# A change to a kernel

A Trainium2 kernel in raw Bass. Each change is traced through the code before it is run; then its result is given, and at the end why.

## The inputs

From the reference program:

~~~python
D_MODEL = 1024
BATCH = 1
SEQ = 256
DEPTH = 1
HEAD_DIM = 64
N_HEADS_MIX = 8
BRANCH_WIDTH = N_HEADS_MIX * HEAD_DIM
N_BRANCHES = 3
IDX_HEADS = 16
IDX_DIM = 64
TOPK_MAX = 256
Q_BLOCK = 128
D_FF = 4 * D_MODEL
LN_EPS = 1e-5
DEEPNORM_ALPHA = (2.0 * DEPTH) ** 0.25
DEEPNORM_BETA = (8.0 * DEPTH) ** -0.25
FORGET_BIAS_MEAN = 3.0
IN_SIZES = (
    BRANCH_WIDTH, BRANCH_WIDTH, BRANCH_WIDTH,
    IDX_HEADS * IDX_DIM, IDX_DIM, IDX_HEADS,
    BRANCH_WIDTH, BRANCH_WIDTH, BRANCH_WIDTH,
    N_HEADS_MIX,
    BRANCH_WIDTH, BRANCH_WIDTH, BRANCH_WIDTH,
    N_BRANCHES * D_MODEL,
)
V_SECTIONS = (2, 8, 12)
IN_COLS = sum(IN_SIZES)
CHUNK = 64
EPS = 1e-6
HG_HEADS = 8
HG_DK = 128
HG_DV = D_MODEL // HG_HEADS
HG_WIDTH_K = HG_HEADS * HG_DK
HG_WIDTH_V = HG_HEADS * HG_DV
GDN_QK_HEADS = 8
GDN_V_HEADS = 16
GDN_DK = 128
GDN_DV = 128
GDN_WIDTH_K = GDN_QK_HEADS * GDN_DK
GDN_WIDTH_V = GDN_V_HEADS * GDN_DV
CONV_K = 4
D_FF_2 = 2816
IN_WIDTH = sum(IN_SIZES_2)
def setup_inputs(seed=0):
    out = dict(first_inputs(seed))
    for name, value in second_inputs(seed + 1).items():
        if name != "x":
            out[name + "_2"] = value
    return out
def setup_inputs(seed=0):
    import zlib
    import numpy as np
    out = dict(_drawn_inputs(seed))
    spreads = {}
    factors = {'b_forget': 59.528,
     'hgrn_lb_logits_2': 3.314,
     'hgrn_out_norm_2': 4.25,
     'gdn_out_norm_2': 3.673,
     'ffn2_norm_2': 3.152}
    for name, (base, spread) in spreads.items():
        noise = np.random.default_rng([zlib.crc32(name.encode()), seed]).standard_normal(out[name].shape)
        drawn = base * np.exp(spread * noise) if base else spread * noise
        out[name] = __import__('jax').numpy.asarray(drawn.astype(out[name].dtype))
    for name, factor in factors.items():
        out[name] = (out[name] * factor).astype(out[name].dtype)
    return out
~~~

## The kernel

This version passes the check below. Parts that the changes do not touch are left out, as marked.

~~~python
from contextlib import ExitStack
import concourse.bass as bass
from concourse import mybir
ALU = mybir.AluOpType
ACT = mybir.ActivationFunctionType
AX_X = mybir.AxisListType.X
F32 = mybir.dt.float32
F32R = mybir.dt.float32r
I32 = mybir.dt.int32
ds = bass.ds
P = 128
T = 256
# ... lines 13 to 26 left out
RING = 3
# ... lines 28 to 45 left out
SECTIONS = (("small", 1), ("qi", 4), ("va", 2), ("gates", 4), ("pairs", 6 * PAIRS), ("branch", 6),
            ("wout", 4), ("ff", 32), ("ffn1", 33), ("ba", 1), ("heads", 48), ("yh", 4), ("yg", 8),
            ("wout2", 4), ("ffn2", 33))
FIRST = {name: sum(n for _, n in SECTIONS[:i]) for i, (name, _) in enumerate(SECTIONS)}
# ... lines 50 to 65 left out
def emit(nc, ctx, a, out):
# ... lines 67 to 307 left out
    def _(sp):
# ... lines 309 to 348 left out
        c0 = FIRST["pairs"]
# ... lines 350 to 354 left out
        c0 = FIRST["branch"]
# ... lines 356 to 379 left out
        c0 = FIRST["ff"]
# ... lines 381 to 409 left out
        c0 = FIRST["heads"]
# ... lines 411 to 416 left out
        for n in range(4):
            c = FIRST["yh"] + n
# ... lines 419 to 499 left out
    def _(act):
# ... lines 501 to 555 left out
        c0 = FIRST["pairs"]
# ... lines 557 to 594 left out
        c0 = FIRST["branch"]
# ... lines 596 to 604 left out
        c0 = FIRST["wout"]
# ... lines 606 to 631 left out
        c0 = FIRST["ff"]
# ... lines 633 to 700 left out
        c0 = FIRST["ffn1"]
# ... lines 702 to 720 left out
        c0 = FIRST["heads"]
        def head(i, gemm, main):
# ... lines 723 to 729 left out
            def raw_copy(j):
                if not gemm:
                    return
                chunk_done(j)
                nc.scalar.activation(raw[:, 2 * j:2 * j + 2, 4:4 + T], G[:, 1 - j, :].rearrange("p (n t) -> p n t", n=2),
                                     ACT.Copy).then_inc(evac[1 - j], 1)
                settle()
# ... lines 737 to 772 left out
            def o_hi(n, k0, k1):
                if n == 1:
                    act.wait_ge(gemm_done, FIRST["yh"])
# ... lines 776 to 788 left out
                                         ACT.Copy).then_inc(yy_ready, 1)
            def y_diagonal():
                if not main:
                    return
                for side in range(2):
                    half = slice(HD * side, HD * side + HD)
                    for e in range(2):
                        ins = nc.scalar.activation(yi[half, :, e, half], M[HD * e:HD * e + HD, 5, 0:T].rearrange(
                            "p (i c) -> p i c", i=TT)[:, :, half], ACT.Copy)
                ins.then_inc(yy_ready, 1)
            def token_rstd(out_, o, total, rstd, scale):
                n = o.shape[1]
                for x in range(n):
                    nc.scalar.activation(out_[:, x, :], o[:, x, :], ACT.Square, scale=scale, accum_out=total[:, x:x + 1])
                settle()
                nc.scalar.activation(rstd, total, ACT.Ln, scale=1.0 / P, bias=eps[:, 1:2])
                settle()
                return nc.scalar.activation(rstd, rstd, ACT.Exp, scale=-0.5)
            if main:
                z_copy(1)
                y_copy(0)
            if not gemm:
                o_hi(1, 0, 4)
            if main:
                act.wait_ge(gemm_done, c0 + i * 6)
                nc.scalar.activation(tok[:, 1, :], M[:, 0, :], ACT.Copy).then_inc(tok_ready, 1)
            if main and gemm:
                act_split(c0 + 5 + RING - 6)
            if main:
                compact(1)
                z_copy(2)
                y_copy(1)
                level_exp(3)
            if not gemm:
                split_half(FIRST["yh"] + 2, 0)
            compact(2)
            z_copy(3)
            y_copy(2)
            if main:
                level_exp(4)
            split_j(0)
            if not gemm:
                o_hi(2, 4, GH - 1)
            compact(3)
            z_copy(4)
            y_copy(3)
            if not gemm:
                split_half(FIRST["yh"] + 2, 1)
            if main:
                level_exp(5)
            raw_copy(0)
            if main:
# ... lines 841 to 849 stand in the diff
            if main:
                level_exp(8)
            split_j(1)
            compact(5)
            z_copy(6)
            y_copy(5)
            y_diagonal()
            if main:
                act.wait_ge(evac[1], EV_HEADS[1] + 3 + (i - 1) * 3)
                nc.scalar.activation(tok[:, :, P:512], tok[:, :, P:512], ACT.Silu)
                own = gates2[:, ds(i - 1, 1), :, :].rearrange("p n b t -> p (n b t)")
                nc.scalar.activation(own, own, ACT.Tanh, scale=0.5).then_inc(gate2_tanh, 1)
                act.wait_ge(wl_ready, i * 8)
            if gemm:
                act.wait_ge(conv_ready, i + 1)
                nc.scalar.activation(acc, acc, ACT.Silu)
                chunk_done(2)
                nc.scalar.activation(hq, G[:, 1, 0:T], ACT.Silu)
            log_exp_set()
            if gemm:
                settle()
                nc.scalar.activation(eh, G[:, 1, T:2 * T], ACT.Exp, scale=-1.0).then_inc(evac[1], 1)
                nc.scalar.activation(eg[:, 0:2 * T], acc[:, 0:2, :].rearrange("p n t -> p (n t)"), ACT.Square).then_inc(sq_ready, 1)
            if main:
                act.wait_ge(hpv_done, i)
                token_rstd(hrs.rearrange("p (i c) -> p i c", i=TT), M[:, 1, 0:T].rearrange("p (i c) -> p i c", i=TT),
                           h_sum, h_rstd, QSCALE).then_inc(hrs_ready, 1)
            split_j(2)
            if gemm:
                act.wait_ge(ss_done, i + 1)
                nc.scalar.activation(eg[:, 2 * T:4 * T], M[:, 2, :], ACT.Ln, bias=eps[:, 1:2])
                settle()
                nc.scalar.activation(eg[:, 2 * T:4 * T], eg[:, 2 * T:4 * T], ACT.Exp, scale=-0.5).then_inc(rs_ready, 1)
            if not gemm:
                act.wait_ge(hss_done, GH)
                nc.scalar.activation(xa_hi[:, GH - 1, :], M[:, 1, T:2 * T], ACT.Copy, scale=vec[:, V_HN:V_HN + 1]
                                     ).then_inc(ohh_ready, 1)
            if gemm:
                if main:
                    act.wait_ge(hss_done, i)
                    nc.scalar.activation(o_h[:, ds(i - 1, 1), :].rearrange("p n t -> p (n t)"), M[:, 1, T:2 * T], ACT.Copy,
                                         scale=vec[:, V_HN:V_HN + 1]).then_inc(hfin, 1)
            if main:
                act.wait_ge(go_done, i)
                token_rstd(zi.rearrange("p i e c -> p (i e) c"), M[:, 5, :].rearrange("p (x c) -> p x c", c=P), o_sum, o_rstd,
                           1.0).then_inc(grs_ready, 1)
            split_j(3)
            if gemm:
                act.wait_ge(vt_done, i + 1)
                nc.scalar.activation(vsd, M[:, 2, :].rearrange("p (i e c) -> p i e c", i=TT, e=2), ACT.Copy).then_inc(v_ready, 1)
                act.wait_ge(lt_pre, i + 1)
                nc.scalar.activation(lt, lt, ACT.Exp).then_inc(lt_ready, 1)
# ... lines 902 to 910 left out
            if not gemm:
                split(FIRST["yh"] + RING)
            if not gemm:
                split(FIRST["yh"] + 1 + RING)
# ... lines 915 to 937 left out
        for c in range(FIRST["yh"] + 2, FIRST["wout2"] - 4):
# ... lines 939 to 943 left out
        c0 = FIRST["wout2"]
# ... lines 945 to 957 left out
    def _(dve):
# ... lines 959 to 963 left out
        def w_low(base, i=0, step=0):
            slot, c = base % RING, base + i * step
            if isinstance(c, int) and c >= CHUNKS:
                return
            dve.wait_ge(hi_ready, c + 1)
            low_of(w_lo[:, slot, :], w_raw[:, slot, :], w_hi[:, slot, :]).then_inc(lo_ready, 1)
        def w_low_half(base, h, i=0, step=0):
            slot = base % RING
            dve.wait_ge(hi_ready, base + i * step + 1)
            part = slice(CHUNK // 2 * h, CHUNK // 2 * (h + 1))
            ins = low_of(w_lo[:, slot, part], w_raw[:, slot, part], w_hi[:, slot, part])
            if h == 1:
                ins.then_inc(lo_ready, 1)
# ... lines 977 to 993 left out
        w_low(1)
        w_low(2)
# ... lines 996 to 998 left out
        w_low(3)
# ... lines 1000 to 1028 left out
        w_low(4)
        qi_copy(1)
        w_low(5)
# ... lines 1032 to 1035 left out
        w_low(6)
        add_scores(1)
        qi_copy(3)
        w_low(7)
        add_scores(2)
        va_copy(0)
        w_low(8)
        add_scores(3)
        va_copy(1)
        w_low(9)
# ... lines 1046 to 1049 left out
        for r in range(TOPK // 8):
            if r in (1, 4, 7):
                w_low(10 + (r - 1) // 3)
# ... lines 1053 to 1063 left out
        c0 = FIRST["pairs"]
        w_low(13)
# ... lines 1066 to 1090 left out
        with dve.Fori(0, PAIRS) as p:
# ... lines 1092 to 1094 left out
            w_low(c0 + 0 + RING, p, 6)
# ... lines 1096 to 1099 left out
            w_low(c0 + 1 + RING, p, 6)
# ... lines 1101 to 1112 left out
            w_low(c0 + 2 + RING, p, 6)
# ... lines 1114 to 1119 left out
            w_low(c0 + 3 + RING, p, 6)
# ... lines 1121 to 1131 left out
            w_low(c0 + 4 + RING, p, 6)
            o_low(2, 4, p)
            o_low(0, 0, p)
            w_low(c0 + 5 + RING, p, 6)
            o_low(1, 2, p)
        settle()
        c0 = FIRST["branch"]
        with dve.Fori(0, 2) as half:
            for i in range(3):
# ... lines 1141 to 1155 left out
                w_low(c0 + i + RING, half, 3)
# ... lines 1157 to 1203 left out
        c0 = FIRST["wout"]
        for c in range(c0, c0 + 2):
            w_low(c + RING)
        layer_norm(1, FIRST["ff"])
        x_low(1)
        w_low(c0 + 2 + RING)
        w_low(c0 + 3 + RING)
# ... lines 1211 to 1239 left out
        c0 = FIRST["ff"]
        ff_square(c0, 0)
        w_low(c0 + RING)
        for g in range(1, FF_STEPS):
            c = c0 + 2 * g - 1
            if g < FF_STEPS - 3:
                w_low(c + RING)
            ff_square(c, g)
            if g >= FF_STEPS - 3:
                w_low(c + RING)
            if g < FF_STEPS - 1:
                w_low(c + 1 + RING)
# ... lines 1252 to 1273 left out
        def ffn(c0, h0):
# ... lines 1275 to 1290 left out
            def steps(i):
                for u in range(2):
                    c = c0 + 2 + 3 * u
                    for n in range(2):
                        hidden(c + n, i, 6, n, (1 + u) % 2 * 2 + n, h0 + 2 + 2 * u + n + i * 4,
                               isinstance(i, int) and u == 1 and n == 1)
                        w_low(c + n + RING, i, 6)
                    if not (isinstance(i, int) and u == 1):
                        w_low(c + 2 + RING, i, 6)
            for n in range(2):
                hidden(c0 + n, 0, 0, n, n, h0 + n, n == 0)
                w_low(c0 + n + RING)
# ... lines 1303 to 1309 left out
        c0 = FIRST["ff"]
        w_low(c0 + 30 + RING)
        w_low(c0 + 31 + RING)
        c0 = FIRST["ffn1"]
        ffn(c0, H_FFN1)
        sum_and_norm(3, c0 + 33, 0.5, 4, gain_mix, lambda: w_low_half(c0 + 31 + RING, 0))
        x_low(3)
        w_low_half(c0 + 31 + RING, 1)
        w_low(c0 + 32 + RING)
# ... lines 1319 to 1330 left out
        w_low(FIRST["ba"] + RING)
        dve.wait_ge(ab_done, 1)
        v.tensor_copy(abx, M[:, 5, 0:4 * VH].rearrange("p (i h) -> p i h", i=TT))
        settle()
        v.tensor_tensor(abx[:, :, 0:VH], abx[:, :, 0:VH], ab2[:, 1, :].unsqueeze(1).to_broadcast([P, TT, VH]), ALU.add)
        v.memset(raw[:, :, 0:4], 0.0)
        v.drain().then_inc(ab_ready, 1)
        dve.wait_ge(abln_ready, 1)
        v.scalar_tensor_tensor(out=gdec, in0=abx[:, :, 0:VH], scalar=0.0, in1=abn, op0=ALU.max, op1=ALU.add)
        plus_one_inverse(beta)
        v.scalar_tensor_tensor(out=gdec, in0=gdec, scalar=-1.0, in1=ab2[:, 0, :].unsqueeze(1).to_broadcast([P, TT, VH]),
                               op0=ALU.mult, op1=ALU.mult).then_inc(g_ready, 1)
        for n, sign in ((0, 1.0), (1, -1.0)):
            v.tensor_scalar(betas[:, :, n, :, :].rearrange("p h i e -> p i h e"),
                            beta.rearrange("p i (h e) -> p i h e", e=2), sign, None, ALU.mult)
        v.memset(zd, 0.0)
        settle()
        dve.wait_ge(built, BUILT_ALL)
        c0 = FIRST["heads"]
        def gain_low(dst, src, gain, hi):
            return v.scalar_tensor_tensor(out=dst, in0=src, scalar=vec[:, gain:gain + 1], in1=hi.bitcast(F32),
                                          op0=ALU.mult, op1=ALU.subtract)
        def hgrn_gate(i):
            dve.wait_ge(hrs_ready, i)
            for b in range(TT):
                ins = v.scalar_tensor_tensor(out=hrs[:, P * b:P * b + P], in0=M[:, 1, P * b:P * b + P],
                                             scalar=h_rstd[:, b:b + 1], in1=hsg[:, b, :], op0=ALU.mult, op1=ALU.mult)
            ins.then_inc(hsq_ready, 1)
        def delta_gate(i):
            dve.wait_ge(grs_ready, i)
            for b in range(TT):
                for e in range(2):
                    x, at = 2 * b + e, T + P * e
                    ins = v.scalar_tensor_tensor(out=zi[:, b, e, :], in0=M[:, 5, P * x:P * x + P], scalar=o_rstd[:, x:x + 1],
                                                 in1=tok[:, b, at:at + P], op0=ALU.mult, op1=ALU.mult)
            ins.then_inc(gsq_ready, 1)
        def delta_out_low(i):
            dve.wait_ge(ogh_ready, i)
            gain_low(xb_lo[:, ds(i * 2 - 2, 2), :].rearrange("p k t -> p (k t)"), M[:, 4, :], V_GN,
                     xb_hi[:, ds(i * 2 - 2, 2), :].rearrange("p k t -> p (k t)")).then_inc(ogl_ready, 1)
        def m4(b):
            return M[:, b, :].rearrange("p (i e c) -> p i e c", i=TT, e=2)
        def head(i, gemm, main):
            def tap(j, n0):
                if not gemm:
                    return
                if j == 1:
                    dve.wait_ge(tap_ready, 1 + n0 // 2 + i * 2)
                for n in range(n0, n0 + 2):
                    ins = v.scalar_tensor_tensor(out=acc[:, n, :], in0=raw[:, n, 1 + j:1 + j + T], scalar=cwt[:, j, n:n + 1],
                                                 in1=acc[:, n, :], op0=ALU.mult, op1=ALU.add)
                if n0 == 2 and j == CONV - 1:
                    ins.then_inc(conv_ready, 1)
# ... lines 1384 to 1392 stand in the diff
                if l == 8:
                    v.tensor_tensor(dd[:, 0, 0:P], hb[:, 0:P], hb[:, P - 1:P].to_broadcast([P, P]), ALU.subtract
                                    ).then_inc(dd_ready, 1)
                    return
                sz = 1 << (l - 1)
                blocks = hb.rearrange("p (n s) -> p n s", s=2 * sz)
                v.tensor_tensor(dd[:, l % 2, :].rearrange("p (n s) -> p n s", s=2 * sz), blocks,
                                blocks[:, :, sz - 1:sz].to_broadcast([P, P // sz, 2 * sz]), ALU.subtract).then_inc(dd_ready, 1)
            def decayed(l):
                if not main:
                    return
                dve.wait_ge(lev_exp, l + (i - 1) * 8)
                sz = 1 << (l - 1)
                if l == 8:
                    v.tensor_tensor(kqd[:, 0, 0:P], hk[:, 0:P], dd[:, 0, 0:P], ALU.mult)
                    v.tensor_tensor(kqd[:, 0, P:T], hq[:, P:T], dd[:, 0, P:T], ALU.mult).then_inc(wl_ready, 1)
                    return
                k_l, q_l, d_k, d_q = (crossed(ap[:, at:], P, l - 1) for ap, at in (
                    (hk, 0), (hq, sz), (dd[:, l % 2, :], 0), (dd[:, l % 2, :], sz)))
                v.tensor_tensor(crossed(kqd[:, l % 2, :], P, l - 1), k_l, d_k, ALU.mult)
                v.tensor_tensor(crossed(kqd[:, l % 2, P + sz:], -P, l - 1), q_l, d_q, ALU.mult).then_inc(wl_ready, 1)
            def scored(l):
                if not main:
                    return
                dve.wait_ge(lev_done, l + 1 + (i - 1) * 9)
                ps = M[:, 2 - 2 * (l % 2), 0:P] if 0 < l < 8 else M[:, 1 if l == 0 else 0, 0:T]
                both_b = [P, 2, P]
                if l == 0:
                    v.tensor_tensor(sct[:, 0:T].rearrange("p (i c) -> p i c", i=2), ps.rearrange("p (i c) -> p i c", i=2),
                                    ident[:].unsqueeze(1).to_broadcast(both_b), ALU.mult).then_inc(sc_used, 1)
                elif l == 8:
                    v.tensor_copy(sct[:, P:3 * P], ps).then_inc(sc_used, 1)
                else:
                    dve.sem_inc(waited, 1)
                    sz = 1 << (l - 1)
                    v.copy_predicated(crossed(sct[:, sz:], P - sz, l - 1),
                                      crossed(lmask[:, l - 1, sz:].bitcast(I32), LEVELS * P - sz, l - 1),
                                      crossed(ps[:, sz:], -sz, l - 1)).then_inc(sc_used, 1)
                settle()
            def inverse(l):
                if not main:
                    return
                sz = 1 << l
                shape = [P, 4, HD // sz, sz]
                if l < LEVELS - 1:
                    dve.wait_ge(ww_done, l + (i - 1) * 5)
                    dve.sem_inc(waited, 1)
                    v.copy_predicated(halved4(xi, l, 0), halved(lmask_t[:, l, :].bitcast(I32), l, 0).unsqueeze(1).to_broadcast(shape),
                                      packed(M[:, 4, 0:T], l).rearrange("p (x n) s -> p x n s", x=4)).then_inc(xx_ready, 1)
                else:
                    dve.wait_ge(wt_done, i)
                    for e in range(2):
                        ins = v.tensor_copy(yi[0:HD, :, e, HD:P],
                                            M[HD * e:HD * e + HD, 4, 0:P].rearrange("p (i c) -> p i c", i=TT))
                    ins.then_inc(yy_ready, 1)
            def o_low(k, k0, k1):
                dve.wait_ge(ohh_ready, k)
                low_of(xa_lo[:, k0:k1, :], o_h[:, k0:k1, :], xa_hi[:, k0:k1, :]).then_inc(ohl_ready, 1)
            def gam_copy():
                v.tensor_copy(gst.rearrange("p i e -> p (i e)"), gams[:, ds(i, 1), :, :].rearrange("p h i e -> p (h i e)")
                              ).then_inc(gbc_ready, 1)
            decayed(1)
            decayed(2)
            if main and gemm:
                w_low_half(c0 + 4 + RING - 6, 0, i, 6)
            inverse(1)
            if not gemm:
                o_low(1, 0, 4)
            if main and gemm:
# ... lines 1462 to 1469 stand in the diff
            decayed(3)
            scored(2)
            middle(5)
            decayed(4)
            if gemm:
                v.tensor_copy(cwt.rearrange("p j n -> p (j n)"), conv[:, ds(i, 1), :, :].rearrange("p h j n -> p (h j n)"))
# ... lines 1476 to 1507 stand in the diff
            if not main:
                dve.wait_ge(gsum_done, 1)
                sums = M[:, 4, 0:3 * VH].rearrange("p (i h e) -> p i h e", i=3, e=2)
                v.tensor_copy(gams[:, :, 0:2, :].rearrange("p h i e -> p i h e"), sums[:, 0:2])
                settle()
                v.tensor_tensor(gams[:, :, 2, :], gams[:, :, 0, :], sums[:, 2], ALU.subtract)
# ... lines 1514 to 1527 stand in the diff
                dve.wait_ge(cross_done, i)
                v.tensor_tensor(r1, vsd[:, 1, :, :], M[:, 4, 0:2 * P].rearrange("p (e c) -> p e c", e=2), ALU.subtract
# ... lines 1530 to 1539 stand in the diff
                    ins = v.tensor_scalar(vn1[:, e, :], M[:, 3, T + P * e:T + P * e + P], bst[:, 1, e:e + 1], None, ALU.mult)
                ins.then_inc(vn1_ready, 1)
# ... lines 1542 to 1555 stand in the diff
                settle()
            if main and gemm:
                delta_gate(i)
            if gemm:
                dve.wait_ge(gam_done, i + 1)
                for e in range(2):
                    for (b, col, sc) in ((0, 0, gst[:, 0, e:e + 1]), (1, 1, gst[:, 2, e:e + 1]), (2, 1, gst[:, 1, e:e + 1])):
                        ins = v.tensor_scalar(lt[:, e, P * b:P * b + P], m4(3)[:, col, e, :], sc, 0.0, ALU.subtract, ALU.min)
                ins.then_inc(lt_pre, 1)
                v.tensor_copy(yi, ident[:].unsqueeze(1).unsqueeze(1).to_broadcast([P, TT, 2, P]))
                w_low_half(c0 + 3 + RING, 0, i, 6)
                dve.wait_ge(lt_ready, i + 1)
                diag = lt.rearrange("p e (b c) -> p e b c", b=3)[:, :, 0:3:2, :]
                v.tensor_tensor(diag, diag, tri[:].unsqueeze(1).unsqueeze(1).to_broadcast([P, 2, 2, P]), ALU.mult)
                dve.wait_ge(lnf_ready, i + 1)
                for b in range(TT):
                    v.tensor_tensor_scan(hb[:, P * b:P * b + P], ones[:], hf[:, P * b:P * b + P], 0.0, ALU.mult, ALU.add)
                v.scalar_tensor_tensor(out=hk, in0=eh, scalar=lb1[:, ds(i, 1)], in1=hr,
                                       op0=ALU.mult, op1=ALU.mult).then_inc(qk_ready, 1)
                settle()
                dve.wait_ge(kq_done, i + 1)
                kk = M[:, 2, 0:3 * P].rearrange("p (b c) -> p b c", b=3)
                for e in range(2):
                    for b in range(TT):
                        v.scalar_tensor_tensor(out=nt[:, b, e, :], in0=kk[:, 2 * b, :], scalar=nbst[:, b, e:e + 1],
                                               in1=lt[:, e, 2 * P * b:2 * P * b + P], op0=ALU.mult, op1=ALU.mult)
                settle()
                v.copy_predicated(yi, lmask[:, 0, :].bitcast(I32).unsqueeze(1).unsqueeze(1).to_broadcast([P, TT, 2, P]), nt)
                v.drain().then_inc(y0_ready, 1)
                if main:
                    delta_out_low(i)
                middle(1)
                middle(2)
                v.tensor_tensor(mt, kk[:, 1, :].unsqueeze(1).to_broadcast([P, 2, P]), lt[:, :, P:T], ALU.mult)
                settle()
                for e in range(2):
                    ins = v.scalar_tensor_tensor(out=lt[:, e, :], in0=M[:, 3, 0:3 * P], scalar=QSCALE, in1=lt[:, e, :],
                                                 op0=ALU.mult, op1=ALU.mult)
                ins.then_inc(lt2_ready, 1)
                dve.wait_ge(tok_done, i + 1)
                v.tensor_copy(tok[:, 0, :], G[:, 1, :]).then_inc(evac[1], 1)
                w_low_half(c0 + 3 + RING, 1, i, 6)
            settle()
        head(0, True, False)
        with dve.Fori(1, GH) as i:
            head(i, True, True)
        head(GH, False, True)
        def sum_low(u):
            dve.wait_ge(ymh_ready, u + 1)
            low_of(xa_lo[:, 2 * u:2 * u + 2, :], o_h[:, 2 * u:2 * u + 2, :], xa_hi[:, 2 * u:2 * u + 2, :]).then_inc(yml_ready, 1)
        dve.wait_ge(gate2_tanh, GH)
        for n in range(4):
            dve.wait_ge(gemm_done, FIRST["yh"] + n + 1)
# ... lines 1609 to 1615 left out
            w_low(FIRST["yh"] + n + RING)
        for n in range(8):
# ... lines 1618 to 1625 left out
            w_low(FIRST["yg"] + n + RING)
            settle()
        sum_low(3)
        c0 = FIRST["wout2"]
        for c in range(c0, c0 + 2):
            w_low(c + RING)
# ... lines 1632 to 1634 left out
        for c in range(c0 + 2, c0 + 4):
            w_low(c + RING)
# ... lines 1637 to 1639 left out
    def _(pe):
# ... lines 1641 to 1803 left out
        c0 = FIRST["pairs"]
# ... lines 1805 to 1871 left out
        c0 = FIRST["branch"]
# ... lines 1873 to 1887 left out
        c0 = FIRST["wout"]
# ... lines 1889 to 1902 left out
        c0 = FIRST["ff"]
# ... lines 1904 to 1960 left out
        normed(tmp, 4, (0, 2))
        c = FIRST["ba"]
        weights_ready(c)
        pe.wait_ge(evac[0], EV_BA)
        first_gemm(c % RING, G[:, 0, :], 3, 1)
        def ab_turned():
            pe.wait_ge(ab_copied, 1)
            for i in range(TT):
                at = 2 * VH * i
                ins = nc.tensor.transpose(M[:, 5, at:at + 2 * VH], ab_t[0:2 * VH, P * i:P * i + P],
                                          ident[0:2 * VH, 0:2 * VH])
            ins.then_inc(ab_done, 1)
        def sums_of_g():
            pe.wait_ge(g_ready, 1)
            for b in range(TT):
                mm(M[:, 4, VH * b:VH * b + VH], tri[:], gdec[:, b, :], start=True, stop=True)
            mm(M[:, 4, 2 * VH:3 * VH], ones[:], gdec[:, 0, :], start=True, stop=True).then_inc(gsum_done, 1)
        c0 = FIRST["heads"]
        def delta_turned(i):
            pe.wait_ge(gsq_ready, i)
            for e in range(2):
                for b in range(TT):
                    ins = nc.tensor.transpose(M[:, 4, T * e + P * b:T * e + P * b + P], zi[:, b, e, :], ident[:])
            ins.then_inc(gss_done, 1)
        def yh_part(tile, k0, k1):
            c = FIRST["yh"] + tile // 2
            if k0 == 0:
                weights_ready(c)
                if tile < 2:
                    pe.wait_ge(evac[tile], EV_Y[tile])
                elif tile == 2:
                    pe.wait_ge(sc_used, 7 + (GH - 1) * 9)
                elif tile in (4, 5):
                    pe.wait_ge(evac[tile - 4], EV_Y[tile - 4] + 1)
                elif tile in (6, 7):
                    pe.wait_ge(yh_used, tile - 5)
            wh, wl = cols(w_hi, c % RING), cols(w_lo, c % RING)
            at = P * (tile % 2)
            for k in range(k0, k1):
                ins = three(yh_bank(tile), (wh[:, k, at:at + P], wl[:, k, at:at + P]), (xa_hi[:, k, :], xa_lo[:, k, :]),
                            k == 0, k == KT - 1)
            if k1 == KT and tile % 2 == 1:
                ins.then_inc(gemm_done, 1)
        def early_yh(n):
            parts = ([(tile, k) for ks in (range(0, 4), range(4, GH - 1)) for tile in range(2) for k in ks]
                     + [(tile, k) for tile in (2, 3) for k in range(GH - 1)])
            if n in (3, 7):
                pe.wait_ge(ohl_ready, 1 + n // 7)
            for _ in range(WARM[n] if n in WARM else 0):
                mm(M[:, 2, 3 * P:4 * P], ident[:], lmask[:, 0, :], start=True, stop=True)
            for tile, k in parts[EARLY[n][0]:EARLY[n][1]] if n in EARLY else ():
# ... lines 2012 to 2018 stand in the diff
                if n % 4 == 0:
                    weights_ready(c0 + 4 + part + i * 6)
                if n == 0:
                    pe.wait_ge(evac[1], EV_HEADS[1] + 2 + i * 3)
                wh, wl = rows4(w_hi, (c0 + 4 + part) % RING), rows4(w_lo, (c0 + 4 + part) % RING)
                blk = slice(P * b, P * b + P)
                for k in range(k0, k0 + 2):
                    x = 4 * part + k
                    ins = three_x(G[:, 1, :] if b == 0 else M[:, 0, :], (xa_hi[:, x, blk], xa_lo[:, x, blk]),
                                  (wh[:, k, :], wl[:, k, :]), x == 0, x == KT - 1)
                if n % 4 == 3:
                    ins.then_inc(gemm_done, 1)
                if n == 5:
                    ins.then_inc(tok_done, 1)
            def quarter(n, part=None):
                if not gemm:
                    return early_yh(n) if part != 0 else None
                if n >= 16:
                    return token_quarter(n - 16)
                j, n = n // 4, n % 4
                slot, bank = (c0 + j) % RING, (j + 1) % 2
                if n == 0 and part != 1:
                    pe.wait_ge(hi_ready if j == 0 else lo_ready, c0 + j + i * 6 + 1)
                    pe.wait_ge(evac[bank], EV_HEADS[bank] + j // 2 + i * (2 + bank))
                wh, wl = cols(w_hi, slot), cols(w_lo, slot)
                t = n // 2
                k0, k1 = {None: (0, 4), 0: (0, 2), 1: (2, 4)}[part]
                if j == 0 and n == 0:
                    for k in range(k0, k1):
                        mm(G[:, bank, 0:T], wh[:, k, 0:P], xa_hi[:, k, :], start=k == 0, stop=False)
                        mm(G[:, bank, 0:T], wh[:, k, 0:P], xa_lo[:, k, :], start=False, stop=False)
                    if part == 1:
                        weights_ready(c0 + i * 6)
                        for k in range(4):
                            mm(G[:, bank, 0:T], wl[:, k, 0:P], xa_hi[:, k, :], start=False, stop=False)
                    return
                for k in range(4 * (n % 2) + k0, 4 * (n % 2) + k1):
                    ins = three(G[:, bank, T * t:T * t + T], (wh[:, k, P * t:P * t + P], wl[:, k, P * t:P * t + P]),
                                (xa_hi[:, k, :], xa_lo[:, k, :]), k == 0, k == KT - 1)
                if n == 3 and part != 0:
                    ins.then_inc(gemm_done, 1)
            def level(l):
                if not main:
                    return
                if l == 0:
                    pe.wait_ge(qk_ready, i)
                    left, right = hk, hq
                else:
                    pe.wait_ge(wl_ready, l + (i - 1) * 8)
                    if l == 1:
                        pe.wait_ge(tok_ready, i)
# ... lines 2070 to 2117 left out
                if not main:
                    return
                pe.wait_ge(xc_ready, l + 1 + (i - 1) * 6)
                for b in range(TT):
                    ins = nc.tensor.transpose(M[:, 5, P * b:P * b + P], xc[:, b, :, :].rearrange("p e c -> p (e c)"), ident[:])
                ins.then_inc(yt_done, 1)
            at_quarter = {0: 0, 1: 1, 2: 2, 4: 3, 5: 4, 7: 5, 8: 6, 10: 7, 11: 8}
            for l in range(1, LEVELS):
                inv_z(l)
                if l > 1 and 2 * l - 3 in at_quarter:
                    level(at_quarter[2 * l - 3])
                quarter(2 * l - 2, 0)
                if l < LEVELS - 1:
                    inv_t(l - 1)
                quarter(2 * l - 2, 1)
                if l == LEVELS - 1:
                    inv_t(l - 1)
                if 2 * l - 2 in at_quarter:
                    level(at_quarter[2 * l - 2])
                if l == LEVELS - 1:
                    quarter(2 * l - 1, 0)
                inv_w(l)
                quarter(2 * l - 1, 1 if l == LEVELS - 1 else None)
                if not main and l == 1:
                    ab_turned()
                if not main and l == 5:
                    sums_of_g()
                if l == LEVELS - 1:
                    level(at_quarter[2 * l - 1])
            quarter(12)
            if main:
                pe.wait_ge(yy_ready, i * 8)
                for e in range(2):
                    ins = mm(M[:, 3, P * e:P * e + P], yi[:, 0, e, :], vsd[:, 0, e, :], start=True, stop=True)
                ins.then_inc(vn0_done, 1)
                pe.wait_ge(sc_used, i * 9)
                pe.wait_ge(tok_ready, i)
                pe.wait_ge(evac[1], EV_HEADS[1] + 3 + (i - 1) * 3)
                mm(M[:, 1, 0:P], sct[:, 0:P], hv[:, 0, :], start=True, stop=True)
                mm(M[:, 1, P:T], sct[:, P:T], hv[:, 1, :], start=True, stop=False)
                mm(M[:, 1, P:T], sct[:, T:3 * P], hv[:, 0, :], start=False, stop=True).then_inc(hpv_done, 1)
            quarter(13)
            def hgrn_turned():
                pe.wait_ge(hsq_ready, i)
                for b in range(TT):
                    blk = slice(P * b, P * b + P)
                    ins = nc.tensor.transpose(M[:, 1, T + P * b:T + P * b + P], hrs[:, blk], ident[:])
                ins.then_inc(hss_done, 1)
            if main:
                pe.wait_ge(vn0_ready, i)
                for e in range(2):
# ... lines 2169 to 2181 stand in the diff
                pe.wait_ge(sq_ready, i + 1)
                mm(M[:, 2, :], ones[:], eg[:, 0:2 * T], start=True, stop=True).then_inc(ss_done, 1)
            if main:
                quarter(15)
            if main and gemm:
                hgrn_turned()
            if main:
                pe.wait_ge(vn1_ready, i)
                for e in range(2):
                    o = [M[:, 5, T * b + P * e:T * b + P * e + P] for b in range(TT)]
                    mm(o[0], lt[:, e, 0:P], vn0[:, e, :], start=True, stop=True)
                    mm(o[1], lt[:, e, P:T], vn0[:, e, :], start=True, stop=False)
                    ins = mm(o[1], lt[:, e, T:3 * P], vn1[:, e, :], start=False, stop=True)
                ins.then_inc(go_done, 1)
            if gemm:
                pe.wait_ge(gbc_ready, i + 1)
                for b in range(TT):
                    for e in range(2):
                        ins = nc.tensor.transpose(M[:, 3, T * b + P * e:T * b + P * e + P],
                                                  gst[:, b, e:e + 1].to_broadcast([P, P]), ident[:])
                ins.then_inc(gam_done, 1)
            quarter(16)
            quarter(17)
            if gemm:
                pe.wait_ge(rs_ready, i + 1)
                for b in range(TT):
                    for e in range(2):
                        ins = nc.tensor.transpose(M[:, 2, T * b + P * e:T * b + P * e + P], acc[:, 2 + e, P * b:P * b + P],
                                                  ident[:])
                ins.then_inc(vt_done, 1)
            quarter(18)
            if main and gemm:
                delta_turned(i)
            quarter(19)
            if gemm:
                pe.wait_ge(qn_ready, i + 1)
                pe.wait_ge(v_ready, i + 1)
                pe.wait_ge(lt_pre, i + 1)
                for bank, x in ((2, acc[:, 1, :]), (3, acc[:, 0, :])):
                    mm(M[:, bank, 0:T], acc[:, 1, 0:P], x, start=True, stop=True)
                    ins = mm(M[:, bank, T:3 * P], acc[:, 1, P:T], x[:, P:T], start=True, stop=True)
                ins.then_inc(kq_done, 1)
            quarter(20)
            quarter(21)
            if gemm:
                pe.wait_ge(y0_ready, i + 1)
                for b in range(TT):
                    for e in range(2):
                        at = T * b + P * e
                        ins = nc.tensor.transpose(M[:, 5, at:at + P], yi[:, b, e, :], ident[:])
                ins.then_inc(t_done, 1)
# ... lines 2233 to 2255 left out
        c0 = FIRST["wout2"]
# ... lines 2257 to 2288 left out
~~~

## The check

Each version is built for the chip and then run in the instruction-level simulator with its race detector on. The run must end, and the outputs must be finite and agree with the reference within bounds. A version can fail by a data race, a semaphore race, a deadlock, NaN or inf, wrong values, a read of memory that it has not written, or a refusal by the build. The simulator fills memory that was never written with NaN and refuses most reads of bytes that still belong to an earlier tile. The race detector takes semaphore waits and drains, with what follows from them, as order. Queue order serves between TensorE's matmuls and transposes, except in the row-tile case below; on another engine it does not order a compute instruction's write after an earlier compute instruction's read, whatever the distance. It also counts as data races, when nothing orders them, two engines on one PSUM bank and 32-partition quadrant, reads included; two matmuls from different row tiles of one tiling mode into one bank and quadrant; and two Pool instructions in which different Q7 cores both read or both write the same 16 partitions, the cores being counted from each operand's start partition. A wait on an engine's compute instruction covers its earlier compute instructions. Most reads of SBUF or PSUM bytes last written under another tensor's name are refused, padding included.

## Change 1, to the kernel above

~~~diff
--- before.py
+++ after.py
@@ -841,9 +841,9 @@
                 level_exp(6)
             compact(4)
             first_tap(0)
-            raw_copy(1)
             z_copy(5)
             y_copy(4)
+            raw_copy(1)
             first_tap(2)
             if main:
                 level_exp(7)
@@ -1384,9 +1384,6 @@
                 settle()
             def chunk_done(j):
                 dve.wait_ge(gemm_done, c0 + j + 1 + i * 6)
-            def w_low_j(j):
-                if gemm:
-                    w_low(c0 + j + RING, i, 6)
             def middle(l):
                 if l > 2 and not main:
                     return
@@ -1462,8 +1459,6 @@
                 w_low_half(c0 + 4 + RING - 6, 1, i, 6)
             scored(0)
             middle(3)
-            if main and gemm:
-                w_low(c0 + 5 + RING - 6, i, 6)
             inverse(2)
             scored(1)
             middle(4)
@@ -1476,32 +1471,33 @@
             if main and gemm:
                 gam_copy()
             settle()
-            middle(6)
             inverse(3)
             scored(3)
+            middle(6)
             if not gemm:
                 o_low(2, 4, GH - 1)
                 w_low_half(FIRST["yh"] + 1, 0)
-            w_low_j(0)
+            if main and gemm:
+                w_low(c0 + 5 + RING - 6, i, 6)
             inverse(4)
             decayed(5)
             scored(4)
             middle(7)
             decayed(6)
-            if not gemm:
-                w_low_half(FIRST["yh"] + 1, 1)
             tap(1, 0)
             scored(5)
             middle(8)
             inverse(5)
             tap(2, 0)
             scored(6)
-            tap(3, 0)
             decayed(7)
             decayed(8)
+            if not gemm:
+                w_low_half(FIRST["yh"] + 1, 1)
+            tap(3, 0)
             tap(1, 2)
+            scored(7)
             tap(2, 2)
-            scored(7)
             inverse(6)
             tap(3, 2)
             scored(8)
@@ -1514,14 +1510,14 @@
                 settle()
                 gam_copy()
             if gemm:
-                w_low_half(c0 + 1 + RING, 0, i, 6)
+                w_low_half(c0 + RING, 0, i, 6)
             if main:
                 dve.wait_ge(vn0_done, i)
                 for e in range(2):
                     ins = v.tensor_scalar(vn0[:, e, :], M[:, 3, P * e:P * e + P], bst[:, 0, e:e + 1], None, ALU.mult)
                 ins.then_inc(vn0_ready, 1)
             if gemm:
-                w_low_half(c0 + 1 + RING, 1, i, 6)
+                w_low_half(c0 + RING, 1, i, 6)
             else:
                 w_low_half(FIRST["yh"] + 2, 0)
             if main:
@@ -1530,10 +1526,10 @@
                                 ).then_inc(r1_ready, 1)
             if not gemm:
                 hgrn_gate(i)
-                w_low_half(FIRST["yh"] + 2, 1)
             if gemm:
                 dve.wait_ge(evac[1], EV_HEADS[1] + 2 + i * 3)
                 v.tensor_scalar(eh, eh, 2.0 ** 62, None, ALU.min).then_inc(eh_ready, 1)
+                w_low_half(c0 + 1 + RING, 0, i, 6)
             if main:
                 dve.wait_ge(vn1_done, i)
                 for e in range(2):
@@ -1542,14 +1538,16 @@
                 if not gemm:
                     dve.wait_ge(ohh_ready, 3)
                     gain_low(xa_lo[:, GH - 1, :], M[:, 1, T:2 * T], V_HN, xa_hi[:, GH - 1, :]).then_inc(ohl_ready, 1)
+                    w_low_half(FIRST["yh"] + 2, 1)
                 else:
                     hgrn_gate(i)
-            w_low_j(2)
             if gemm:
+                w_low_half(c0 + 1 + RING, 1, i, 6)
+                w_low_half(c0 + 2 + RING, 0, i, 6)
                 dve.wait_ge(rs_ready, i + 1)
                 v.tensor_tensor(acc[:, 0:2, :].rearrange("p n t -> p (n t)"), acc[:, 0:2, :].rearrange("p n t -> p (n t)"),
                                 eg[:, 2 * T:4 * T], ALU.mult).then_inc(qn_ready, 1)
-            if gemm:
+                w_low_half(c0 + 2 + RING, 1, i, 6)
                 settle()
                 v.memset(raw[:, :, 0:4], 0.0)
                 v.tensor_copy(beta_head, betas[:, ds(i, 1), :, :, :].rearrange("p h s i e -> p (h s i e)"))
@@ -2012,7 +2010,7 @@
                 yh_part(tile, k, k + 1)
         WARM = {1: 2, 2: 1}
         EARLY = {3: (0, 2), 4: (2, 4), 5: (4, 6), 6: (6, 7), 7: (7, 9), 8: (9, 11), 9: (11, 13), 10: (13, 14),
-                 11: (14, 17), 12: (17, 19), 13: (19, 21), 14: (21, 25), 15: (25, 28)}
+                 11: (14, 16), 12: (16, 18), 13: (18, 21), 14: (21, 25), 15: (25, 28)}
         def head(i, gemm, main):
             def token_quarter(n):
                 part, b, k0 = n // 4, n % 4 // 2, 2 * (n % 2)
@@ -2169,13 +2167,13 @@
                     ins = mm(M[:, 4, P * e:P * e + P], mt[:, e, :], vn0[:, e, :], start=True, stop=True)
                 ins.then_inc(cross_done, 1)
             quarter(14)
-            if main and not gemm:
-                hgrn_turned()
             if main:
                 pe.wait_ge(r1_ready, i)
                 for e in range(2):
                     ins = mm(M[:, 3, T + P * e:T + P * e + P], yi[:, 1, e, :], r1[:, e, :], start=True, stop=True)
                 ins.then_inc(vn1_done, 1)
+            if main and not gemm:
+                hgrn_turned()
             if not main:
                 quarter(15)
             if gemm:
~~~

### Trace

1. The hunks, in the diff's order.
 - ACT `head`: `raw_copy(1)` (reads G bank 0, writes `raw[:, 2:4]`, increments `evac[0]`) moves below `z_copy(5)` and `y_copy(4)`, still before `first_tap(2)`.
 - DVE: the helper `w_low_j` is removed.
 - DVE: `w_low(c0 + 5 + RING - 6, i, 6)` leaves its place after `middle(3)`.
 - DVE: `middle(6)` goes below `scored(3)`. That `w_low` takes the place of `w_low_j(0)`. The second half of `FIRST["yh"] + 1`, `tap(3, 0)` and `scored(7)` shift.
 - DVE: the halves around the `vn0_done` wait now build chunk `c0 + RING`, not `c0 + 1 + RING`.
 - DVE: `c0 + 1 + RING` is split around the `vn1_done` wait, and `c0 + 2 + RING` around the `rs_ready` wait. The second half of `FIRST["yh"] + 2` moves later.
 - PE: `EARLY` has new bounds at 11, 12 and 13.
 - PE: `hgrn_turned()` for the last head moves after the `vn1_done` increment.

2. ACT `raw_copy(1)`. It waits `chunk_done(1)`, that is, PE having finished quarter 7. Its readers are `first_tap(2)` on ACT, printed after it in the new order, and the DVE taps with n0 = 2, behind `tap_ready`. The bank is needed again by PE quarter 12 (j = 3, bank (3+1)%2 = 0), which waits `evac[0]`. Could `z_copy(5)` or `y_copy(4)` need something after that? Their bodies are left out. By their indices they belong to levels PE reaches around quarters 6 to 9, before quarter 12 asks for this bank. No cycle shows in the printed lines.

3. Order of the low chunks with RING = 3, main and gemm both true, at trip i. Offsets are from c0 + 6i. The code before the change builds 1 (halves), 2, 3, 4, 5, 6. The new code builds 1 (halves), then `c0 + 5 + 3 - 6` = 2, then `c0 + 3` = 3 (halves), 4 (halves), 5 (halves), and 6 (the `c0 + 3 + RING` halves). The sequence is still ascending, so `lo_ready` keeps its meaning of chunk number plus one. Slots are `base % RING`, and 6 is a multiple of 3, so slots match on both engines. `w_low_j` has no remaining printed caller.

4. Chunk 2 moved later. PE needs it at quarter 8: `pe.wait_ge(hi_ready if j == 0 else lo_ready, c0 + j + i * 6 + 1)` with j = 2. DVE now reaches it after `inverse(3)` and `scored(3)`. Those need `inv_w(3)` and `level(3)`, which PE issues at l = 3 around quarters 4 and 5, before quarter 8. Does `middle(6)` add a wait? In its printed body it has none. The order is feasible.

5. Chunk 3 is needed by quarters 12 to 15. For n = 12 the code sets `j, n = n // 4, n % 4`, so j = 3, n = 0 and part is None. The test `if n == 0 and part != 1:` is true, and PE waits `lo_ready >= c0 + 3 + 6i + 1`.

6. Who supplies that count? In the new code it is
 `w_low_half(c0 + RING, 0, i, 6)`, then `if main: dve.wait_ge(vn0_done, i)` with the `vn0` multiplies, then `w_low_half(c0 + RING, 1, i, 6)`.
 Only the half with `if h == 1:` does `ins.then_inc(lo_ready, 1)`. So the increment for chunk 3 stands behind the wait on `vn0_done`.

7. Who supplies `vn0_done`? PE has `quarter(12)`, then `if main:` with `pe.wait_ge(yy_ready, i * 8)`, then the two matmuls into bank 3 of M and `ins.then_inc(vn0_done, 1)`. The increment is after `quarter(12)` in PE's stream. A wait stalls the PE queue in order, so it cannot run ahead of the stalled quarter.

8. Trip i = 0 (`head(0, True, False)`). main is false, so DVE skips the `vn0_done` wait. Chunk c0+2 came from `w_low(FIRST["ba"] + RING)`, because "ba" has one chunk and precedes "heads". Both halves of c0+3 follow `scored(8)`, which returns at once, and the `gsum_done` block. That block needs `sums_of_g`, issued on PE at l = 5 before quarter 12. PE then gets `lo_ready` = c0+4 and passes. Chunks 4, 5 and 6 follow, and `lo_ready` ends at c0+7. The `rs_ready` wait before the second half of chunk 5 depends on `ss_done`, which PE issues after quarter 15 and before quarter 20, where chunk 5 is needed. That one closes.

9. Trip i = 1, first of the Fori. DVE builds chunks c0+7 and c0+8, so `lo_ready` reaches c0+9. PE runs quarters 0 to 11 and `level(8)`. DVE gets through `scored(8)`, does half 0 of chunk c0+9, and waits `vn0_done >= 1`. The count is 0, since head 0 skipped that PE block. PE sits in `quarter(12)` on `lo_ready >= c0 + 3 + 6 + 1` = c0+10, with the count at c0+9. DVE waits for PE's later instruction, and PE waits for DVE's later instruction.

10. Can another increment break the cycle? Among the printed lines, low chunks increment `lo_ready` only inside `w_low` and `w_low_half` on DVE, one per chunk. Before the change, halves of chunk c0+4 stood at this place; PE first wants those at quarter 16, after `vn0_done`, while chunk 3 was already complete from `w_low_j(0)` near `inverse(4)`. That explains why the same shape passed. A spare count in left-out lines would make every PE wait on this semaphore one chunk loose, and nothing printed suggests that. The cycle stands; middle and last Fori trips would have it too but are never reached.

11. Remaining places. Chunk 4 is split around `vn1_done`, issued on PE after quarter 14, and is wanted at quarter 16, so it does not cycle. In the last head, `EARLY` still covers parts 0 to 28 without gap: 14–16, 16–18, 18–21, 21–25. `hgrn_turned` now follows `vn1_done`; DVE runs `hgrn_gate(i)` before its `vn1_done` wait, and the `ohh_ready` wait with the moved half comes after that wait. Taps stay ordered by `settle()` and `tap_ready`.

12. Weighing. The hunk at `vn0_done` makes DVE hold back the very `lo_ready` count that PE needs before it can give `vn0_done`. This holds on every schedule, at the first main-and-gemm head. Trip 0 shows no earlier race or bad read in the printed lines. The forecast is a deadlock between PE at `quarter(12)` and DVE at `dve.wait_ge(vn0_done, i)`, i = 1.

Verdict before the run: it deadlocks (chance of passing: 3 in 100).

### Result

The version deadlocked.

~~~text
DeadlockException: Deadlock detected!
simulate(): machine quiescent with 13 timeline(s) still parked — deadlock:
  Core 0: DVE waits for PE, PE waits for DVE.
  The program has branches, so an instruction said to be still to come may never run.
  Core 0: DVE is stuck at I-3467 (TensorScalarPtr, kernel.py:1517): vn0_done (Sem237) is 0 and must be >= 1. PE I-7872 (Matmult, kernel.py:2149) would add 1, but comes 15 instructions after I-7854, where PE is stuck; 1 more instruction would add to it.
  Core 0: PE is stuck at I-7854 (RegisterAlu, just before kernel.py:1643): lo_ready (Sem125) is 120 and must be >= 121. DVE I-3301 (TensorTensor, kernel.py:963) adds 1 on each pass of its loop, and DVE is stuck in that loop at I-3467; 35 more instruc
~~~

## Trying a fix

Step 9 found this. Its c0+9 and c0+10 are the message's 120 and 121: PE stuck on lo_ready in quarter(12), DVE on vn0_done at 0. The repair finishes chunk c0 + RING before that wait. Chunks 4 and 5, split around vn1_done and rs_ready, need no move.

~~~diff
--- before.py
+++ after.py
@@ -1512,4 +1512,5 @@
             if gemm:
                 w_low_half(c0 + RING, 0, i, 6)
+                w_low_half(c0 + RING, 1, i, 6)
             if main:
                 dve.wait_ge(vn0_done, i)
@@ -1517,7 +1518,5 @@
                     ins = v.tensor_scalar(vn0[:, e, :], M[:, 3, P * e:P * e + P], bst[:, 0, e:e + 1], None, ALU.mult)
                 ins.then_inc(vn0_ready, 1)
-            if gemm:
-                w_low_half(c0 + RING, 1, i, 6)
-            else:
+            if not gemm:
                 w_low_half(FIRST["yh"] + 2, 0)
             if main:
~~~

Both halves of chunk 3 now precede the vn0_done wait, so lo_ready reaches 121, quarter(12) proceeds and the vn0 matmuls follow. The ascending order and one increment per chunk stay, and the second half needs the same hi_ready count as the first. The last head keeps its yh half after the vn0 block. The remaining risk is a second fault in the later moves, above all in the last head, which the deadlock would have hidden. Chance of passing: 87 in 100.

The patched version passed the check.

The run confirms that the patch cures the fault: the stall at i = 1 is gone, and no second one shows in the last head. The patched version was not run on a chip. It adds no wait. It gives up one part of the change, the split of `c0 + RING` around the `vn0_done` wait; both halves now stand before it. The moves of chunks 4 and 5 stay and passed with the rest, though no run tested them alone.

## Why change 1 failed

The deciding rule comes from the code: each queue reaches its own increment only after the wait before it. Here each of the two increments stood behind the wait that the other had to meet. Before the change, `w_low_j(0)` completed chunk 3 before the vn0 wait, and only halves of `c0 + 1 + RING`, first wanted at quarter 16, stood around it. A chip would likely hang as well (not run): the Trainium skill's page on debugging hangs names unsatisfiable semaphore waits as a cause.

The trace in hindsight. The forecast before the first run was right. Steps 5 to 7 and 9 decided it, naming the wait, the trip and both counts. Step 2 leaned on the left-out bodies of `z_copy` and `y_copy`; the patched version keeps that move of `raw_copy(1)` and passed. Step 10 left open a spare `lo_ready` count in unseen lines; the shortfall of exactly one, at the trip it names, settles that. The stop at i = 1 shows that trip 0 ended without deadlock, as step 8 had it. The pass of the patched version agrees with step 11 on chunk 4 and the last head.

To carry over. When a change moves a producer's work past a wait, find the consumer's first wait for a count that includes that work and check that it does not come before the instruction that meets the wait just crossed. For work split into halves, count only the half that increments, and trace the first loop trip in which both blocks run.
